# A change to a kernel

A Trainium2 kernel in raw Bass. Each change is traced through the code before it is run; then its result is given, and at the end why.

## The inputs

From the reference program:

~~~python
D_MODEL = 1024
BATCH = 1
SEQ = 256
DEPTH = 2
ATT_HEADS = 4
D_ATT = D_MODEL // 2
ATT_DV = D_ATT // ATT_HEADS
ATT_DK = ATT_DV // 2
CC_CH = D_MODEL // 4
CC_GROUPS = 4
CC_K = 31
SC_CH = D_MODEL // 4
SC_K = 3
D_MIX = D_ATT + CC_CH + SC_CH
Q_COLS = ATT_HEADS * 2 * ATT_DK
K_COLS = ATT_HEADS * 2 * ATT_DK
V_COLS = ATT_HEADS * ATT_DV
CC_COLS = 2 * CC_CH
SC_COLS = 3 * SC_CH
D_IN = Q_COLS + K_COLS + V_COLS + CC_COLS + SC_COLS
D_FF = ((8 * D_MODEL // 3 + 255) // 256) * 256
MEM_LEN = 256
XA_HEADS = 4
XA_HD = D_MODEL // XA_HEADS
Q_BLOCK = 128
EPS = 1e-6
kernel_name = "hymba_style_diffattn_conformer_shortconv_hybrid"
_drawn_inputs = setup_inputs
def setup_inputs(seed: int = 0) -> dict:
    key = jax.random.key(seed)
    ks = iter(jax.random.split(key, 40))
    def nrm(shape, scale):
        return jax.random.normal(next(ks), shape, jnp.float32) * scale
    def gain(shape):
        return 1.0 + nrm(shape, 0.02)
    L, D, F = DEPTH, D_MODEL, D_FF
    return {
        "x": nrm((BATCH, SEQ, D), 1.0),
        "mem": nrm((BATCH, MEM_LEN, D), 1.0),
        "ffn1_norm": gain((L, D)),
        "ffn1_w_gate": nrm((L, D, F), D ** -0.5),
        "ffn1_w_up": nrm((L, D, F), D ** -0.5),
        "ffn1_w_down": nrm((L, F, D), F ** -0.5),
        "mix_norm": gain((L, D)),
        "w_in": nrm((L, D, D_IN), D ** -0.5),
        "lam_q1": nrm((L, ATT_DK), 0.1),
        "lam_k1": nrm((L, ATT_DK), 0.1),
        "lam_q2": nrm((L, ATT_DK), 0.1),
        "lam_k2": nrm((L, ATT_DK), 0.1),
        "diff_subln": gain((L, ATT_DV)),
        "cc_dw": nrm((L, CC_K, CC_CH), CC_K ** -0.5),
        "cc_dw_b": nrm((L, CC_CH), 0.01),
        "cc_ln_g": gain((L, CC_CH)),
        "cc_ln_b": nrm((L, CC_CH), 0.01),
        "sc_dw": nrm((L, SC_K, SC_CH), SC_K ** -0.5),
        "w_out": nrm((L, D_MIX, D), D_MIX ** -0.5),
        "xa_norm": gain((L, D)),
        "mem_norm": gain((L, D)),
        "xa_wq": nrm((L, D, XA_HEADS * XA_HD), D ** -0.5),
        "xa_wkv": nrm((L, D, 2 * XA_HEADS * XA_HD), D ** -0.5),
        "xa_wo": nrm((L, XA_HEADS * XA_HD, D), D ** -0.5),
        "ffn2_norm": gain((L, D)),
        "ffn2_w_gate": nrm((L, D, F), D ** -0.5),
        "ffn2_w_up": nrm((L, D, F), D ** -0.5),
        "ffn2_w_down": nrm((L, F, D), F ** -0.5),
        "final_norm": gain((D,)),
    }
def setup_inputs(seed=0):
    import zlib
    import numpy as np
    out = dict(_drawn_inputs(seed))
    spreads = {}
    factors = {'ffn1_norm': 3.739,
     'lam_q1': 3.103,
     'lam_k2': 2.801,
     'diff_subln': 4.854,
     'cc_dw_b': 7.347,
     'cc_ln_g': 6.607,
     'cc_ln_b': 8.0,
     'xa_norm': 8.0,
     'mem_norm': 8.0,
     'ffn2_norm': 6.05,
     'final_norm': 2.745}
    for name, (base, spread) in spreads.items():
        noise = np.random.default_rng([zlib.crc32(name.encode()), seed]).standard_normal(out[name].shape)
        drawn = base * np.exp(spread * noise) if base else spread * noise
        out[name] = __import__('jax').numpy.asarray(drawn.astype(out[name].dtype))
    for name, factor in factors.items():
        out[name] = (out[name] * factor).astype(out[name].dtype)
    return out
~~~

## The kernel

This version passes the check below. Parts that the changes do not touch are left out, as marked.

~~~python
from contextlib import ExitStack
import concourse.bass as bass
from concourse import mybir
F32 = mybir.dt.float32
F32R = mybir.dt.float32r
BF16 = mybir.dt.bfloat16
ALU = mybir.AluOpType
ACT = mybir.ActivationFunctionType
AX_X = mybir.AxisListType.X
P = 128
EPS = 1e-6
NORMS = ("ffn1_norm", "mix_norm", "xa_norm", "ffn2_norm", "mem_norm")
D, T, L, F = 1024, 256, 2, 2816
HEADS, DK, DV = 4, 64, 128
CC, KC, KS = 256, 31, 3
XH, XD = 4, 256
KD = D // P
TT = T // P
N = 512
CF = N // 2
STEPS = F // CF
# ... lines 22 to 28 stand in the diff
B_IN = B_FFN1 + FFN_BLOCKS
B_KV = B_IN + 11
B_OUT = B_KV + 8
B_Q = B_OUT + 4
B_O = B_Q + 4
B_FFN2 = B_O + 4
# ... lines 35 to 58 left out
        self.sem, self.order, self.n, self.next = sem, {e: i for i, e in enumerate(events)}, len(events), 0
        assert len(self.order) == self.n
    def one(self, event):
        assert self.order[event] == self.next % self.n, event
        self.next += 1
        return 1
    def at(self, layer, event):
        return layer * self.n + self.order[event] + 1
def hymba_kernel(nc, x_d, mem_d, memT_d, w_d, par_d, const_d, fin_d, out_d):
    ctx = ExitStack()
    with ctx:
        def sb(name, shape, dt=F32):
            return ctx.enter_context(nc.sbuf_tensor(name, shape, dt))
        def sem(name):
            return ctx.enter_context(nc.semaphore(name))
        def signals(name, events):
            return Signals(sem(name), events)
# ... lines 76 to 85 left out
        const = sb("const", [P, NCONST])
        ident = const[:, K_ID:K_ID + P]
        mean_w = const[:, K_MEAN:K_MEAN + P]
# ... lines 89 to 97 stand in the diff
        nrinv = sb("nrinv", [P, TT])
        ssm = sb("ssm", [P, TT])
        rmem = sb("rmem", [P, TT])
        junk = sb("junk", [P, D], BF16)
        zqk = sb("zqk", [P, 2, TT, N])
        qkT = sb("qkT", [P, 2 * HEADS, T])
# ... lines 104 to 107 left out
        gbc = sb("gbc", [P, TT, N])
        gch = sb("gch", [P, TT, CC])
        sig = sb("sig", [P, TT, CC])
        u_pad = sb("u_pad", [P, 2, KC - 1 + T])
        s_pad = sb("s_pad", [P, 2, KS - 1 + T])
        gbT = sb("gbT", [P, 2, T])
        on_sb = sb("on_sb", [P, TT, HEADS, DV])
        acc = sb("acc", [P, 2, T])
# ... lines 116 to 122 stand in the diff
        probT = sb("probT", [P, 2, 2, P])
        o_sb = gch[:, :, :].rearrange("p t c -> p (t c)").rearrange("p (h d) -> p h d", h=HEADS)
        sg = sig
        h_sb = u_sb
        kx = sb("kx", [P, TT, D])
        m_raw = kx[:, :, :].rearrange("p t n -> p (t n)").rearrange("p (k m) -> p k m", k=KD)
        vx = sb("vx", [P, TT, D])
        kxT = sb("kxT", [P, KD, T])
        e_x = e_sb[:, :, 0, :]
        o_x = s_sb
# ... lines 133 to 139 stand in the diff
        lam2 = sb("lam2", [P, 2])
        elam = sb("elam", [P, 2])
        lam = sb("lam", [P, 1])
        gsub = sb("gsub", [P, 1])
        fing = gbc[:, :, :].rearrange("p t n -> p (t n)")
        y = vx
        G = [ctx.enter_context(nc.psum_tensor(f"G{i}", [P, N], F32)) for i in range(4)]
        DB = [ctx.enter_context(nc.psum_tensor(f"D{i}", [P, N], F32)) for i in range(4)]
        s_x = [sem("x_loaded0"), sem("x_loaded1")]
# ... lines 149 to 160 left out
        s_rmem = sem("rmem_ready")
        s_ssm = sem("ssm_ready")
        s_xup = sem("x_updated")
# ... lines 164 to 173 left out
        s_hlo = sem("hT_lo_ready")
        s_gained = sem("x_times_final_gain")
# ... lines 176 to 192 stand in the diff
            + ["sso1", "on1", "oT0", "oT1"])
        att_pool = signals("att_pool", ["ro0", "ro1"])
        def steps(*parts):
            return [f"{name}{s + d}" for s in range(10) for name, d in parts if 0 <= s + d < 8]
        xa_pe = signals("xa_pe", ["hqT0", "S0"] + steps(("pT", 0), ("S", 1), ("pv", -1), ("oT", -2)) + ["hqT1"])
        xa_act = signals("xa_act", ["hq0", "hqT0", "exp0", "hq1"] + steps(("pT", 0), ("exp", 1), ("o", -1), ("oT", -2))
                         + ["hqT1"])
        xa_dve = signals("xa_dve", ["max0"] + steps(("rden", 0), ("max", 1), ("oT", -2)))
        for s_ in (xa_pe, xa_act):
            order = sorted(s_.order, key=s_.order.get)
# ... lines 203 to 209 stand in the diff
        SCALE = DK ** -0.5
        XSCALE = XD ** -0.5
        SLOPES = [2.0 ** (-8.0 * (h + 1) / HEADS) for h in range(HEADS)]
        def width(i):
            return (PIECES[i][1] - PIECES[i][0]) * N if i < len(PIECES) else BLOCK
# ... lines 215 to 230 left out
        def _(sp):
# ... lines 232 to 236 left out
            with sp.Fori(0, L) as l:
# ... lines 238 to 242 left out
                sp.dma_start(vx[:, :, :], mem_d.rearrange("(t p) n -> p t n", p=P)).then_inc(s_mem, 16)
# ... lines 244 to 248 left out
                sp.wait_ge(s_fin[t], 1)
                sp.dma_start(out_d[tok(t), :], y[:, t, :]).then_inc(s_out, 16)
# ... lines 251 to 275 stand in the diff
                last.then_inc(s_rinv, 1)
            product = kxT[:, 0:2, :]
            def taps(out, src, weights_at, n, ks, event):
                table = par[:, weights_at:weights_at + 2 * n].rearrange("p (c j) -> p c j", c=2)
                for j in ks:
                    w = table[:, :, j:j + 1].to_broadcast([P, 2, T])
                    last = nc.gpsimd.tensor_tensor(out if j == ks[0] else product, src[:, :, j:j + T], w, ALU.mult)
                    if j != ks[0]:
                        pool.drain()
                        last = nc.gpsimd.tensor_tensor(out, out, product, ALU.add)
                    if event is not None and j == ks[-1]:
                        last.then_inc(conv_pool.sem, conv_pool.one(event))
                    pool.drain()
            with pool.Fori(0, L) as l:
# ... lines 290 to 296 stand in the diff
                taps(acc_end, u_pad, C_CCW, KC, range(TAPS_V, KC), "acc")
                pool.wait_ge(conv_act.sem, conv_act.at(l, "gbT"))
                taps(accs[:, :, :], s_pad, C_SCW, KS, range(KS), None)
                nc.gpsimd.tensor_tensor(accs[:, :, :], accs[:, :, :], gbT[:, :, :], ALU.mult
# ... lines 301 to 307 stand in the diff
            norm(L, 0)
        @block.scalar
        def _(act):
            A = nc.scalar.activation
            def split(l, i, j=0):
                act.wait_ge(s_blk, l * NB + 2 * SLOTS * j + i + 1)
                s, W = i % SLOTS, width(i)
                act.wait_ge(w_in[s], 16 * (l * ROUNDS + 2 * j + i // SLOTS + 1))
                A(w_hi[:, s, 0:W], w_raw[:, s, 0:W], ACT.Copy).then_inc(s_hi, 1)
            def norm_start(l, phase, splits):
                for k in range(KD):
                    if k in splits:
                        split(l, splits[k])
                    act.wait_ge(s_xT, l * 32 + phase * 8 + k + 1)
                    if k >= 6:
                        act.wait_ge(s_alo, l * 32 + phase * 8 + k - 1)
                    A(a_hi[:, k, :], xT(k), ACT.Copy, scale=gain(NORMS[phase], k)).then_inc(s_ahi, 1)
# ... lines 325 to 333 stand in the diff
                act.wait_ge(s_blk, SLOTS + l * NB + (B_FFN1, B_FFN2)[f] + 6 * j + (3 * c + 1 if c else 2))
                for t in range(TT):
                    A(sg[:, t, :], G[2 * (c % 2) + t][:, 0:CF], ACT.Silu, scale=rinv[:, t:t + 1]
# ... lines 337 to 341 left out
            def memory_hi(l):
                act.wait_ge(s_mraw, 16 * l + 16)
                for k in range(KD):
                    last = A(m_hi[:, k, :], m_raw[:, k, :], ACT.Copy, scale=gain("mem_norm", k))
                last.then_inc(mm_.sem, mm_.one("hi"))
                for t in range(TT):
# ... lines 348 to 362 stand in the diff
                def step(j, c):
                    n = base + 3 * c
# ... lines 365 to 381 left out
            def mixer(l):
                norm_start(l, 1, {4: B_IN + 2})
                squares(l, 1, 0)
                squares(l, 1, 1)
                act.wait_ge(att_dve.sem, att_dve.at(l, "lam2"))
                A(elam[:, :], lam2[:, :], ACT.Exp).then_inc(att_act.sem, att_act.one("elam"))
# ... lines 388 to 395 stand in the diff
                  ).then_inc(conv_act.sem, conv_act.one("uT"))
                split(l, B_IN + 4)
                act.wait_ge(s_blk, SLOTS + l * NB + B_IN + 4)
                for t in range(TT):
                    last = A(gbc[:, t, :], G[2 + t][:, :], ACT.Copy, scale=rinv[:, t:t + 1])
                last.then_inc(conv_act.sem, conv_act.one("gbc"))
                split(l, B_IN + 5)
                split(l, B_IN + 6)
                act.wait_ge(conv_pe.sem, conv_pe.at(l, "sT"))
                A(s_pad[:, :, KS - 1:], DB[1][:, :].rearrange("p (c t) -> p c t", c=2), ACT.Copy
                  ).then_inc(conv_act.sem, conv_act.one("sT"))
                act.wait_ge(conv_pe.sem, conv_pe.at(l, "gbT"))
                A(gbT[:, :, :], DB[2][:, :].rearrange("p (c t) -> p c t", c=2), ACT.Copy
                  ).then_inc(conv_act.sem, conv_act.one("gbT"))
                split(l, B_IN + 7)
                for w, name in enumerate("qk"):
# ... lines 412 to 414 left out
                    last.then_inc(att_act.sem, att_act.one(name))
                    split(l, B_IN + 8 + 2 * w)
                    for b in range(2):
                        act.wait_ge(att_pe.sem, att_pe.at(l, f"{name}T{b}"))
                        last = A(qkT[:, 4 * w + 2 * b:4 * w + 2 * b + 2, :],
                                 DB[(3, 0, 1, 2)[2 * w + b]][:, :].rearrange("p (h t) -> p h t", h=2), ACT.Copy)
                    last.then_inc(att_act.sem, att_act.one(f"{name}T"))
# ... lines 422 to 426 left out
                last.then_inc(att_act.sem, att_act.one("v"))
                act.wait_ge(s_rmem, l + 1)
                def exp(u):
                    W = P * (u // HEADS + 1)
                    act.wait_ge(att_dve.sem, att_dve.at(l, f"max{u}"))
                    for c in range(2):
                        last = A(e_sb[:, u % 2, c, 0:W], s_sb[:, c, 0:W], ACT.Exp, scale=SCALE,
                                 bias=nmx[:, u % 2, c:c + 1], accum_out=den[:, u % 2, c:c + 1])
                    last.then_inc(att_act.sem, att_act.one(f"exp{u}"))
                def o_copy(t):
                    act.wait_ge(att_pe.sem, att_pe.at(l, f"pv{HEADS * t + HEADS - 1}"))
                    if t:
                        act.wait_ge(att_dve.sem, att_dve.at(l, "on0"))
                    A(o_sb[:, :, :], G[3][:, :].rearrange("p (h d) -> p h d", h=HEADS), ACT.Copy
                      ).then_inc(att_act.sem, att_act.one(f"o{t}"))
                exp(0)
                for u in units:
# ... lines 444 to 450 stand in the diff
                        act.wait_ge(conv_pool.sem, conv_pool.at(l, "sc"))
# ... lines 452 to 465 stand in the diff
                        for t in range(TT):
# ... lines 467 to 472 stand in the diff
                def kx_copy(ch):
                    act.wait_ge(att_pe.sem, att_pe.at(l, f"kx{ch}"))
                    for b in range(2):
                        last = A(kxT[:, 4 * ch + 2 * b:4 * ch + 2 * b + 2, :],
                                 G[b][:, :].rearrange("p (h t) -> p h t", h=2), ACT.Copy)
                    last.then_inc(att_act.sem, att_act.one(f"kx{ch}"))
                def o_hi(t):
                    act.wait_ge(att_pe.sem, att_pe.at(l, f"oT{t}"))
                    A(a_hi[:, A_ATT:, tok(t)], G[2 + t][:, :].rearrange("p (h t) -> p h t", h=HEADS), ACT.Copy,
                      scale=gsub[:, 0:1]).then_inc(att_act.sem, att_act.one(f"oT{t}"))
# ... lines 483 to 490 left out
            def cross(l):
# ... lines 492 to 495 left out
                def hq_copy(ch):
                    act.wait_ge(s_blk, SLOTS + l * NB + B_Q + 2 * ch + 2)
                    for t in range(TT):
                        last = A(hq[:, t, ch * N:(ch + 1) * N], G[2 * ch + t][:, :], ACT.Copy,
                                 scale=rinv[:, t:t + 1])
# ... lines 501 to 507 left out
                def exp(u):
                    act.wait_ge(xa_dve.sem, xa_dve.at(l, f"max{u}"))
                    A(e_x[:, u % 2, :], G[0][:, 0:T], ACT.Exp, scale=XSCALE, bias=nmx[:, u % 2, 0:1],
                      accum_out=den[:, u % 2, 0:1]).then_inc(xa_act.sem, xa_act.one(f"exp{u}"))
                def oT_hi(u):
                    h, t = u // 2, u % 2
                    act.wait_ge(xa_pe.sem, xa_pe.at(l, f"oT{u}"))
                    A(a_hi[:, 2 * h:2 * h + 2, tok(t)], G[3][:, 0:T].rearrange("p (k t) -> p k t", k=2),
                      ACT.Copy).then_inc(xa_act.sem, xa_act.one(f"oT{u}"))
                def probT_copy(u):
                    act.wait_ge(xa_pe.sem, xa_pe.at(l, f"pT{u}"))
                    A(probT[:, u % 2, :, :], G[1][:, 0:T].rearrange("p (k t) -> p k t", k=2), ACT.Copy
                      ).then_inc(xa_act.sem, xa_act.one(f"pT{u}"))
# ... lines 521 to 533 stand in the diff
                        hqT_copy(1)
                    if u < 8:
                        probT_copy(u)
                    if u < 7:
                        exp(u + 1)
# ... lines 539 to 542 left out
                    if u in XA_SPLITS:
                        split(l, XA_SPLITS[u])
            act.dma_start(const[:, 0:P], const_d[:, 0:P]).then_inc(s_id, 16)
            for n in range(2):
                act.dma_start(x[:, :, n * N:(n + 1) * N],
# ... lines 548 to 562 stand in the diff
            A(y[:, 0, :], y[:, 0, :], ACT.Copy, scale=rinv[:, 0:1]).then_inc(s_fin[0], 1)
        @block.vector
        def _(dve):
            V = nc.vector
            def split(l, i, j=0):
                dve.wait_ge(s_hi, l * NB + 2 * SLOTS * j + i + 1)
                s, W = i % SLOTS, width(i)
                V.tensor_tensor(w_lo[:, s, 0:W], w_raw[:, s, 0:W], w_hi[:, s, 0:W].bitcast(F32), ALU.subtract
                                ).then_inc(s_lo, 1)
            def a_lo_part(l, phase, ks):
                for k in ks:
                    dve.wait_ge(s_ahi, l * 32 + phase * 8 + k + 1)
                    V.scalar_tensor_tensor(a_lo[:, k, :], xT(k), gain(NORMS[phase], k),
                                           a_hi[:, k, :].bitcast(F32), ALU.mult, ALU.subtract).then_inc(s_alo, 1)
            def x_update(n, factor):
                for t in range(TT):
                    xs = x[:, t, n * N:(n + 1) * N]
                    V.scalar_tensor_tensor(xs, DB[2 * n + t][:, :], factor, xs, ALU.mult, ALU.add
                                           ).then_inc(s_xup, 1)
            def first_half(l, phase, factor):
                dve.wait_ge(s_half, l * 4 + phase + 1)
                x_update(0, factor)
# ... lines 585 to 590 left out
            def hidden(l, f, j, c):
                dve.wait_ge(s_rinv, l * 4 + 3 * f + 1)
                for t in range(TT):
                    dve.wait_ge(s_silu, l * 4 * STEPS + f * 2 * STEPS + 4 * j + 2 * c + t + 1)
                    V.scalar_tensor_tensor(h_sb[:, t, :], G[2 * (c % 2) + t][:, CF:2 * CF], rinv[:, t:t + 1],
                                           sg[:, t, :], ALU.mult, ALU.mult).then_inc(s_h, 1)
# ... lines 597 to 600 left out
            def ffn(l, f):
                base = (B_FFN1, B_FFN2)[f]
# ... lines 603 to 619 left out
                if f == 0:
                    dve.wait_ge(mm_.sem, mm_.at(l, "hi"))
                    for k in range(KD):
                        last = V.scalar_tensor_tensor(m_lo[:, k, :], m_raw[:, k, :], gain("mem_norm", k),
                                                      m_hi[:, k, :].bitcast(F32), ALU.mult, ALU.subtract)
                    last.then_inc(mm_.sem, mm_.one("lo"))
                step(PAIRS, 2)
# ... lines 627 to 636 stand in the diff
                    x_update(1, 0.5)
            def mixer(l):
                for i in range(2):
                    q, k = C_LAM + 2 * i * DK, C_LAM + (2 * i + 1) * DK
                    last = V.scalar_tensor_tensor(lamj[:, i, :], par[:, q:q + DK], 1.0, par[:, k:k + DK],
                                                  ALU.mult, ALU.mult, accum_out=lam2[:, i:i + 1])
                last.then_inc(att_dve.sem, att_dve.one("lam2"))
                V.tensor_scalar(gsub[:, :], col(C_SUB), col(C_REST), None, ALU.mult)
                dve.wait_ge(att_act.sem, att_act.at(l, "elam"))
# ... lines 646 to 656 stand in the diff
                last.then_inc(conv_dve.sem, conv_dve.one("u"))
                split(l, B_IN + 3)
                def taps(ks):
                    for j in ks:
                        for c in range(2):
                            w = col(C_CCW + c * KC + j)
                            src = u_pad[:, c, j:j + T]
                            if j == 0:
                                V.tensor_scalar(acc[:, c, :], src, w, col(C_CCB + c), ALU.mult, ALU.add)
                            else:
                                V.scalar_tensor_tensor(acc[:, c, :], src, w, acc[:, c, :], ALU.mult, ALU.add)
                        dve.drain()
                split(l, B_IN + 4)
                dve.wait_ge(conv_act.sem, conv_act.at(l, "uT"))
                taps(range(0, 3))
                split(l, B_IN + 5)
                taps(range(3, 6))
                dve.wait_ge(conv_act.sem, conv_act.at(l, "gbc"))
                dve.wait_ge(s_blk, SLOTS + l * NB + B_IN + 5)
                for t in range(TT):
                    last = V.scalar_tensor_tensor(gch[:, t, :], G[t][:, 0:CC], rinv[:, t:t + 1],
                                                  gbc[:, t, CC:2 * CC], ALU.mult, ALU.mult)
# ... lines 679 to 687 stand in the diff
                    dve.wait_ge(att_pe.sem, att_pe.at(l, f"S{u}"))
                    if u:
                        dve.wait_ge(att_act.sem, att_act.at(l, f"exp{u - 1}"))
                    dist = const[:, K_DIST + t * T:K_DIST + t * T + W]
                    for c in range(2):
                        V.scalar_tensor_tensor(s_sb[:, c, 0:W], dist, -SLOPES[h] / SCALE, DB[c][:, 0:W],
                                               ALU.mult, ALU.add)
                    dve.drain()
                    V.reduce_max(mx[:, :], s_sb[:, :, 0:W], AX_X)
                    dve.drain()
                    V.tensor_scalar(nmx[:, u % 2, :], mx[:, :], -SCALE, None, ALU.mult
                                    ).then_inc(att_dve.sem, att_dve.one(f"max{u}"))
# ... lines 700 to 706 stand in the diff
                    V.tensor_scalar(e_sb[:, u % 2, 1, 0:W], e_sb[:, u % 2, 1, 0:W], rden[:, 1:2], None, ALU.mult)
                    dve.drain()
                    if u:
                        dve.wait_ge(att_pe.sem, att_pe.at(l, f"aT{u - 1}"))
                    V.scalar_tensor_tensor(prob[:, 0:W], e_sb[:, u % 2, 0, 0:W], rden[:, 0:1],
                                           e_sb[:, u % 2, 1, 0:W], ALU.mult, ALU.subtract
                                           ).then_inc(att_dve.sem, att_dve.one(f"a{u}"))
                def o_squares(t):
                    dve.wait_ge(att_act.sem, att_act.at(l, f"o{t}"))
                    for h in range(HEADS):
                        last = V.scalar_tensor_tensor(on_sb[:, t, h, :], o_sb[:, h, :], 1.0, o_sb[:, h, :],
                                                      ALU.mult, ALU.mult, accum_out=sso[:, t, h:h + 1])
                    last.then_inc(att_dve.sem, att_dve.one(f"sso{t}"))
                def o_norm(t):
                    dve.wait_ge(att_pool.sem, att_pool.at(l, f"ro{t}"))
# ... lines 722 to 733 stand in the diff
                                        ).then_inc(conv_dve.sem, conv_dve.one("acc"))
                        dve.drain()
                    if u == 4:
                        dve.wait_ge(conv_pe.sem, conv_pe.at(l, "mean"))
                        for c in range(2):
                            V.tensor_tensor(acc[:, c, :], acc[:, c, :], DB[2][:, 0:T], ALU.subtract)
                        dve.drain()
                        V.tensor_tensor(sq[:, :, :], acc[:, :, :], acc[:, :, :], ALU.mult
                                        ).then_inc(conv_dve.sem, conv_dve.one("sq"))
# ... lines 743 to 745 left out
                    if u == 5:
                        o_norm(0)
                        dve.wait_ge(conv_act.sem, conv_act.at(l, "schi"))
                        V.tensor_tensor(a_lo[:, A_SC:A_SC + 2, :], accs[:, :, :],
                                        a_hi[:, A_SC:A_SC + 2, :].bitcast(F32), ALU.subtract
# ... lines 751 to 771 stand in the diff
                V.tensor_tensor(a_lo[:, A_CC:A_CC + 2, :], acc[:, :, :],
                                a_hi[:, A_CC:A_CC + 2, :].bitcast(F32), ALU.subtract
                                ).then_inc(conv_dve.sem, conv_dve.one("cclo"))
                def o_lo(t):
                    dve.wait_ge(att_act.sem, att_act.at(l, f"oT{t}"))
# ... lines 777 to 781 left out
                o_norm(1)
                o_lo(0)
# ... lines 784 to 791 stand in the diff
                split(l, B_O)
                def row_max(u):
                    dve.wait_ge(xa_pe.sem, xa_pe.at(l, f"S{u}"))
                    V.reduce_max(mx[:, u % 2:u % 2 + 1], G[0][:, 0:T], AX_X)
                    dve.drain()
                    V.tensor_scalar(nmx[:, u % 2, 0:1], mx[:, u % 2:u % 2 + 1], -XSCALE, None, ALU.mult
                                    ).then_inc(xa_dve.sem, xa_dve.one(f"max{u}"))
                def oT_lo(u):
                    h, t = u // 2, u % 2
                    dve.wait_ge(xa_act.sem, xa_act.at(l, f"oT{u}"))
                    V.tensor_tensor(a_lo[:, 2 * h:2 * h + 2, tok(t)],
                                    G[3][:, 0:T].rearrange("p (k t) -> p k t", k=2),
# ... lines 804 to 821 stand in the diff
            dve.sem_inc(s_xup, FIRST)
            dve.wait_ge(s_init, 1)
            with dve.Fori(0, L) as l:
# ... lines 825 to 830 left out
            dve.drain()
            for t in range(TT):
                V.tensor_tensor(y[:, t, :], x[:, t, :], fing, ALU.mult).then_inc(s_gained, 1)
            dve.drain()
            dve.wait_ge(s_rinv, 4 * L + 1)
            V.tensor_scalar(y[:, 1, :], y[:, 1, :], rinv[:, 1:2], None, ALU.mult).then_inc(s_fin[1], 1)
        @block.tensor
        def _(pe):
# ... lines 839 to 872 left out
            def last_down(l, i, hi, lo, ks, phase):
                whi, wlo = weights(l, i)
                for c in range(2):
                    for n, k in enumerate(ks):
                        w = slice(n * D + c * N, n * D + (c + 1) * N)
                        for t in range(TT):
                            if (c, n, t) == (1, 1, 1):
                                pe.wait_ge(s_xup, FIRST + l * 16 + phase * 4 + 2)
# ... lines 881 to 894 left out
            def first_blocks(l, i, phase):
                def second_half():
                    pe.wait_ge(s_xup, FIRST + l * 16 + phase * 4)
# ... lines 898 to 914 left out
            def ffn(l, f):
                base = (B_FFN1, B_FFN2)[f]
# ... lines 917 to 945 left out
            def mixer(l):
# ... lines 947 to 952 left out
                pe.wait_ge(conv_act.sem, conv_act.at(l, "gbc"))
# ... lines 954 to 959 left out
                pe.wait_ge(att_act.sem, att_act.at(l, "q"))
# ... lines 961 to 963 left out
                pe.wait_ge(conv_act.sem, conv_act.at(l, "gbT"))
                pe.wait_ge(att_act.sem, att_act.at(l, "k"))
                transpose_pairs(lambda t, i: zqk[:, 1, t, i * P:(i + 1) * P], [DB[1], DB[2]], att_pe, ["kT0", "kT1"])
                wide(l, B_IN + 10, a_hi, a_lo, G[2:4], range(4, 8))
                def S(u):
# ... lines 969 to 975 left out
                    last.then_inc(att_pe.sem, att_pe.one(f"S{u}"))
                def aT(u):
# ... lines 978 to 980 left out
                    last.then_inc(att_pe.sem, att_pe.one(f"aT{u}"))
                def pv(u):
                    t, h = u // HEADS, u % HEADS
                    pe.wait_ge(att_act.sem, att_act.at(l, f"aT{u}"))
                    if u == HEADS:
                        pe.wait_ge(att_act.sem, att_act.at(l, "o0"))
# ... lines 987 to 989 left out
                    last.then_inc(att_pe.sem, att_pe.one(f"pv{u}"))
                pe.wait_ge(att_act.sem, att_act.at(l, "kT"))
                S(0)
                pe.wait_ge(mm_.sem, mm_.at(l, "lo"))
                def moment(event, src, bank):
                    if event == "mean":
                        pe.wait_ge(att_act.sem, att_act.at(l, "kv1"))
                    pe.wait_ge(conv_dve.sem, conv_dve.at(l, {"mean": "acc", "var": "sq"}[event]))
# ... lines 998 to 1001 left out
                for u in units:
                    if u in (4, 6):
                        pe.wait_ge(att_act.sem, att_act.at(l, f"kv{u // 2 - 2}"))
                    if u == 6:
                        pe.wait_ge(conv_act.sem, conv_act.at(l, "std"))
# ... lines 1007 to 1010 left out
                    if u == 0:
                        pe.wait_ge(att_act.sem, att_act.at(l, "v"))
# ... lines 1013 to 1020 left out
                def kx_transposes(ch):
                    transpose_pairs(lambda t, i: kx[:, t, (4 * ch + i) * P:(4 * ch + i + 1) * P], [G[0], G[1]],
                                    att_pe, [None, f"kx{ch}"])
                def o_transposes(t):
                    pe.wait_ge(att_dve.sem, att_dve.at(l, f"on{t}"))
# ... lines 1026 to 1035 stand in the diff
                o_transposes(1)
                pe.wait_ge(att_act.sem, att_act.at(l, "kx0"))
                kx_transposes(1)
                pe.wait_ge(att_dve.sem, att_dve.at(l, "oT1"))
# ... lines 1040 to 1042 left out
            def cross(l):
                pe.wait_ge(att_act.sem, att_act.at(l, "kx1"))
# ... lines 1045 to 1060 left out
                def pT(u):
                    pe.wait_ge(xa_act.sem, xa_act.at(l, f"exp{u}"))
# ... lines 1063 to 1102 left out
            pe.wait_ge(s_x[0], 16)
            x_transposes(range(4))
            pe.wait_ge(s_x[1], 16)
# ... lines 1106 to 1120 left out
    at = 0
# ... lines 1122 to 1197 left out
~~~

## The check

Each version is built for the chip and then run in the instruction-level simulator with its race detector on. The run must end, and the outputs must be finite and agree with the reference within bounds. A version can fail by a data race, a semaphore race, a deadlock, NaN or inf, wrong values, a read of memory that it has not written, or a refusal by the build. The simulator fills memory that was never written with NaN and refuses most reads of bytes that still belong to an earlier tile.

## Change 1, to the kernel above

~~~diff
--- before.py
+++ after.py
@@ -22,7 +22,7 @@
 PAIRS = (STEPS - 3) // 2
 BLOCK = 2048
 SLOTS = 3
-FIRST = 3
+FIRST = 4
 FFN_BLOCKS = 3 * STEPS
 PIECES = ((0, 1), (1, 2), (2, 4))
 B_FFN1 = len(PIECES) - 1
@@ -89,9 +89,9 @@
         par = sb("par", [P, NPAR])
         zeros = sb("zeros", [P, N], BF16)
         half = sb("half", [P, 8])
-        over_d = sb("over_d", [P, 8])
         over_dv = sb("over_dv", [P, 8])
-        eps = sb("eps", [P, 1])
+        eps = sb("eps", [P, 8])
+        one = sb("one", [P, 1])
         ssq = sb("ssq", [P, 2, TT])
         var = sb("var", [P, TT])
         rinv = sb("rinv", [P, TT])
@@ -116,7 +116,7 @@
         accs = sb("accs", [P, 2, T])
         acc_end = on_sb[:, 1, :, :].rearrange("p h d -> p (h d)").rearrange("p (c t) -> p c t", c=2)
         sq = sig
-        rstd = sb("rstd", [P, T])
+        std = sb("std", [P, T])
         s_sb = sb("s_sb", [P, 2, T])
         e_sb = sb("e_sb", [P, 2, 2, T])
         prob = sb("prob", [P, T])
@@ -133,7 +133,7 @@
         mx = sb("mx", [P, 2])
         nmx = sb("nmx", [P, 2, 2])
         den = sb("den", [P, 2, 2])
-        rden = sb("rden", [P, 2])
+        rden = sb("rden", [P, 4])
         sso = sb("sso", [P, TT, HEADS])
         varo = sb("varo", [P, TT, HEADS])
         ro = sb("ro", [P, TT, HEADS])
@@ -176,17 +176,17 @@
         s_fin = [sem("final_ready0"), sem("final_ready1")]
         mm_ = signals("mem_ready", ["hi", "lo"])
         conv_pe = signals("conv_pe", ["uT", "sT", "gbT", "mean", "var"])
-        conv_act = signals("conv_act", ["ecg", "uT", "gbc", "sT", "gbT", "std", "schi", "esilu", "cchi"])
+        conv_act = signals("conv_act", ["sig", "uT", "gbc", "sT", "gbT", "std", "schi", "sigmoid", "cchi"])
         conv_dve = signals("conv_dve", ["u", "gch", "acc", "sq", "sclo", "norm", "cc", "cclo"])
         conv_pool = signals("conv_pool", ["acc", "sc"])
         units = range(TT * HEADS)
         att_pe = signals("att_pe", ["qT0", "qT1", "kT0", "kT1", "S0", "S1"] + [
             f"{e}{u + d}" for u in units for e, d in (("pv", -1), ("aT", 0), ("S", 2))
-            if 0 <= u + d < len(units) and f"{e}{u + d}" != "pv7"] + ["pv7", "kx0", "oT0", "oT1", "kx1"])
+            if 0 <= u + d < len(units) and f"{e}{u + d}" != "pv7"] + ["kx0", "pv7", "oT0", "oT1", "kx1"])
         att_act = signals("att_act", ["elam", "q", "qT", "k", "kT", "v", "exp0"] + [
             e for u in units for e in
-            ([f"exp{u + 1}"] if u + 1 < len(units) else []) + [f"aT{u}"] + (["o0"] if u == 4 else [])
-            + ([f"kv{u // 2}"] if u % 2 else [])] + ["o1", "kx0", "oT0", "oT1", "kx1"])
+            ([f"exp{u + 1}"] if u + 1 < len(units) else []) + ([f"kv{u // 2}"] if u % 2 else [])
+            + [f"aT{u}"] + (["o0"] if u == 4 else [])] + ["o1", "kx0", "oT0", "oT1", "kx1"])
         att_dve = signals("att_dve", ["lam2", "lam", "max0"] + [
             e for u in units for e in
             [f"a{u}"] + ([f"max{u + 1}"] if u + 1 < len(units) else []) + (["sso0"] if u == 4 else []) + (["on0"] if u == 5 else [])]
@@ -203,7 +203,7 @@
             order.remove("hqT1")
             order.insert(order.index("pT1"), "hqT1")
             s_.order = {e: i for i, e in enumerate(order)}
-        XA_SPLITS = {1: B_O + 1, 3: B_O + 2, 5: B_O + 3, 7: B_FFN2, 9: B_FFN2 + 1}
+        XA_SPLITS = {4: B_O + 2, 6: B_O + 3, 8: B_FFN2, 9: B_FFN2 + 1}
         XA_BLOCKS = {4: 0, 6: 1, 8: 2}
         TAPS_V = 18
         TAPS_V = 18
@@ -251,25 +251,23 @@
             sp.wait_ge(s_out, 16 * TT)
         @block.gpsimd
         def _(pool):
-            def rsqrt(out, sum_sq, v, scale, n):
-                nc.gpsimd.tensor_tensor(v, sum_sq, scale[:, 0:n], ALU.mult)
-                pool.drain()
-                nc.gpsimd.tensor_scalar(v, v, EPS, None, ALU.add)
+            def rsqrt(out, mean_sq, v, n):
+                nc.gpsimd.tensor_tensor(v, mean_sq, eps[:, 0:n], ALU.add)
                 pool.drain()
                 return nc.gpsimd.tensor_tensor(out, v, half[:, 0:n], ALU.pow)
             nc.gpsimd.memset(half[:, :], -0.5)
-            nc.gpsimd.memset(over_d[:, :], 1.0 / D)
             nc.gpsimd.memset(over_dv[:, :], 1.0 / DV)
             nc.gpsimd.memset(zeros[:, :], 0.0)
             nc.gpsimd.memset(u_pad[:, :, :], 0.0)
             nc.gpsimd.memset(s_pad[:, :, :], 0.0)
+            nc.gpsimd.memset(one[:, :], 1.0)
             nc.gpsimd.memset(eps[:, :], EPS).then_inc(s_init, 1)
             pool.drain()
             def norm(l, phase):
                 pool.wait_ge(s_ssq, l * 4 + phase + 1)
                 nc.gpsimd.tensor_tensor(var[:, :], ssq[:, 0, :], ssq[:, 1, :], ALU.add)
                 pool.drain()
-                last = rsqrt(rinv[:, :], var[:, :], var[:, :], over_d, TT)
+                last = rsqrt(rinv[:, :], var[:, :], var[:, :], TT)
                 if phase == 1:
                     pool.drain()
                     last = nc.gpsimd.tensor_scalar(nrinv[:, :], rinv[:, :], -1.0, None, ALU.mult)
@@ -290,7 +288,7 @@
                 norm(l, 0)
                 pool.drain()
                 pool.wait_ge(s_ssm, l + 1)
-                rsqrt(rmem[:, :], ssm[:, :], var[:, :], over_d, TT).then_inc(s_rmem, 1)
+                rsqrt(rmem[:, :], ssm[:, :], var[:, :], TT).then_inc(s_rmem, 1)
                 pool.drain()
                 norm(l, 1)
                 pool.wait_ge(conv_act.sem, conv_act.at(l, "uT"))
@@ -301,7 +299,9 @@
                                         ).then_inc(conv_pool.sem, conv_pool.one("sc"))
                 for t in range(TT):
                     pool.wait_ge(att_dve.sem, att_dve.at(l, f"sso{t}"))
-                    rsqrt(ro[:, t, :], sso[:, t, :], varo[:, t, :], over_dv, HEADS
+                    nc.gpsimd.tensor_tensor(varo[:, t, :], sso[:, t, :], over_dv[:, 0:HEADS], ALU.mult)
+                    pool.drain()
+                    rsqrt(ro[:, t, :], varo[:, t, :], varo[:, t, :], HEADS
                           ).then_inc(att_pool.sem, att_pool.one(f"ro{t}"))
                 norm(l, 2)
                 norm(l, 3)
@@ -325,9 +325,9 @@
             def squares(l, phase, n):
                 for t in range(TT):
                     act.drain()
-                    if t == 0:
-                        act.wait_ge(s_xup, FIRST + l * 16 + phase * 4 - 2 * (1 - n))
-                    last = A(junk[:, 0:N], x[:, t, n * N:(n + 1) * N], ACT.Square, accum_out=ssq[:, n, t:t + 1])
+                    act.wait_ge(s_xup, FIRST + l * 16 + phase * 4 - 3 + 2 * n + t)
+                    last = A(junk[:, 0:N], x[:, t, n * N:(n + 1) * N], ACT.Square, scale=D ** -0.5,
+                             accum_out=ssq[:, n, t:t + 1])
                 if n == 1:
                     last.then_inc(s_ssq, 1)
             def silu(l, f, j, c):
@@ -348,15 +348,12 @@
                     act.drain()
                     if t == 0:
                         act.wait_ge(s_mem, 16 * l + 16)
-                    last = A(junk[:, :], vx[:, t, :], ACT.Square, accum_out=ssm[:, t:t + 1])
+                    last = A(junk[:, :], vx[:, t, :], ACT.Square, scale=D ** -0.5, accum_out=ssm[:, t:t + 1])
                 last.then_inc(s_ssm, 1)
             def ffn(l, f):
                 base = (B_FFN1, B_FFN2)[f]
-                if f == 0:
-                    norm_start(l, 0, {0: 0, 1: 1, 2: 2, 4: 3, 6: 4})
-                else:
-                    norm_start(l, 3, {4: base + 2})
-                    squares(l, 3, 0)
+                norm_start(l, 3 * f, {4: base + 2} if f else {0: 0, 1: 1, 2: 2, 4: 3, 6: 4})
+                squares(l, 3 * f, 0)
                 squares(l, 3 * f, 1)
                 act.wait_ge(s_rinv, l * 4 + 3 * f + 1)
                 silu(l, f, 0, 0)
@@ -388,8 +385,11 @@
                 act.wait_ge(s_rinv, l * 4 + 2)
                 act.wait_ge(s_blk, SLOTS + l * NB + B_IN + 2)
                 for t in range(TT):
-                    last = A(sig[:, t, :], G[t][:, CC:2 * CC], ACT.Exp, scale=nrinv[:, t:t + 1])
-                last.then_inc(conv_act.sem, conv_act.one("ecg"))
+                    A(sig[:, t, :], G[t][:, CC:2 * CC], ACT.Exp, scale=nrinv[:, t:t + 1])
+                act.drain()
+                A(sig[:, :, :], sig[:, :, :], ACT.Ln, bias=one[:, 0:1])
+                act.drain()
+                A(sig[:, :, :], sig[:, :, :], ACT.Exp, scale=-1.0).then_inc(conv_act.sem, conv_act.one("sig"))
                 split(l, B_IN + 3)
                 act.wait_ge(conv_pe.sem, conv_pe.at(l, "uT"))
                 A(u_pad[:, :, KC - 1:], DB[0][:, :].rearrange("p (c t) -> p c t", c=2), ACT.Copy
@@ -444,7 +444,7 @@
                     split(l, B_KV + u + 2)
                     if u == 5:
                         act.wait_ge(conv_pe.sem, conv_pe.at(l, "var"))
-                        A(rstd[:, :], DB[3][:, 0:T], ACT.Sqrt, bias=eps[:, 0:1]).then_inc(conv_act.sem, conv_act.one("std"))
+                        A(std[:, :], DB[3][:, 0:T], ACT.Sqrt, bias=eps[:, 0:1]).then_inc(conv_act.sem, conv_act.one("std"))
                     if u + 1 < len(units):
                         exp(u + 1)
                     if u == 5:
@@ -452,14 +452,11 @@
                         A(a_hi[:, A_SC:A_SC + 2, :], accs[:, :, :], ACT.Copy).then_inc(conv_act.sem, conv_act.one("schi"))
                     if u == 7:
                         act.wait_ge(conv_dve.sem, conv_dve.at(l, "norm"))
-                        A(sq[:, :, :], acc[:, :, :], ACT.Exp, scale=-1.0
-                          ).then_inc(conv_act.sem, conv_act.one("esilu"))
-                    act.wait_ge(att_pe.sem, att_pe.at(l, f"aT{u}"))
-                    kt = u // HEADS + 1
-                    A(probT[:, 0, 0:kt, :], G[2][:, 0:kt * P].rearrange("p (k t) -> p k t", k=kt), ACT.Copy
-                      ).then_inc(att_act.sem, att_act.one(f"aT{u}"))
-                    if u == 4:
-                        o_copy(0)
+                        A(sq[:, :, :], acc[:, :, :], ACT.Exp, scale=-1.0)
+                        act.drain()
+                        A(sq[:, :, :], sq[:, :, :], ACT.Ln, bias=one[:, 0:1])
+                        act.drain()
+                        A(sq[:, :, :], sq[:, :, :], ACT.Exp, scale=-1.0).then_inc(conv_act.sem, conv_act.one("sigmoid"))
                     if u % 2:
                         act.wait_ge(s_blk, SLOTS + l * NB + B_KV + u + 1)
                         ch = u // 2
@@ -467,6 +464,12 @@
                             last = A((kx, vx)[ch // 2][:, t, (ch % 2) * N:(ch % 2 + 1) * N], kv_banks(ch)[t][:, :],
                                      ACT.Copy, scale=rmem[:, t:t + 1])
                         last.then_inc(att_act.sem, att_act.one(f"kv{ch}"))
+                    act.wait_ge(att_pe.sem, att_pe.at(l, f"aT{u}"))
+                    kt = u // HEADS + 1
+                    A(probT[:, 0, 0:kt, :], G[2][:, 0:kt * P].rearrange("p (k t) -> p k t", k=kt), ACT.Copy
+                      ).then_inc(att_act.sem, att_act.one(f"aT{u}"))
+                    if u == 4:
+                        o_copy(0)
                 act.wait_ge(conv_dve.sem, conv_dve.at(l, "cc"))
                 A(a_hi[:, A_CC:A_CC + 2, :], acc[:, :, :], ACT.Copy).then_inc(conv_act.sem, conv_act.one("cchi"))
                 o_copy(1)
@@ -521,13 +524,14 @@
                 def o_copy(u):
                     act.wait_ge(xa_dve.sem, xa_dve.at(l, f"rden{u}"))
                     act.wait_ge(xa_pe.sem, xa_pe.at(l, f"pv{u}"))
-                    A(o_x[:, u % 2, :], G[2][:, 0:T], ACT.Copy, scale=rden[:, u % 2:u % 2 + 1]
+                    A(o_x[:, u % 2, :], G[2][:, 0:T], ACT.Copy, scale=rden[:, u % 4:u % 4 + 1]
                       ).then_inc(xa_act.sem, xa_act.one(f"o{u}"))
                 split(l, B_Q + 3)
                 hq_copy(0)
                 split(l, B_O)
                 hqT_copy(0)
                 exp(0)
+                split(l, B_O + 1)
                 hq_copy(1)
                 for u in range(10):
                     if u == 1:
@@ -548,15 +552,13 @@
                               x_d[:, n * N:(n + 1) * N].rearrange("(t p) n -> p t n", p=P)).then_inc(s_x[n], 16)
             act.dma_start(const[:, P:], const_d[:, P:]).then_inc(s_const, 16)
             act.wait_ge(s_init, 1)
-            act.wait_ge(s_x[0], 16)
-            squares(0, 0, 0)
             with act.Fori(0, L) as l:
                 act.wait_ge(s_par, 16 * l + 16)
                 ffn(l, 0)
                 mixer(l)
                 cross(l)
                 ffn(l, 1)
-                squares(l + 1, 0, 0)
+            squares(L, 0, 0)
             squares(L, 0, 1)
             act.wait_ge(s_gained, 1)
             act.wait_ge(s_rinv, 4 * L + 1)
@@ -627,10 +629,9 @@
                 if f == 0:
                     split(l, base + FFN_BLOCKS)
                 hidden_lo(l, f, PAIRS, 2, slot=1)
+                first_half(l, 3 * f, 0.5)
                 if f == 0:
                     split(l, base + FFN_BLOCKS + 1)
-                first_half(l, 3 * f, 0.5)
-                if f == 0:
                     second_half(l, 0, B_IN - 1, 0.5, B_IN + 2)
                 else:
                     dve.wait_ge(s_blk, SLOTS + l * NB + NB)
@@ -646,11 +647,7 @@
                 V.scalar_tensor_tensor(lam[:, :], elam[:, 0:1], col(C_INIT), elam[:, 1:2], ALU.add, ALU.subtract
                                        ).then_inc(att_dve.sem, att_dve.one("lam"))
                 dve.wait_ge(s_rinv, l * 4 + 2)
-                dve.wait_ge(conv_act.sem, conv_act.at(l, "ecg"))
-                V.tensor_scalar(sig[:, :, :], sig[:, :, :], 1.0, None, ALU.add)
-                dve.drain()
-                V.reciprocal(sig[:, :, :], sig[:, :, :])
-                dve.drain()
+                dve.wait_ge(conv_act.sem, conv_act.at(l, "sig"))
                 for t in range(TT):
                     last = V.scalar_tensor_tensor(u_sb[:, t, :], G[t][:, 0:CC], rinv[:, t:t + 1], sig[:, t, :],
                                                   ALU.mult, ALU.mult)
@@ -679,9 +676,10 @@
                 last.then_inc(conv_dve.sem, conv_dve.one("gch"))
                 split(l, B_IN + 6)
                 taps(range(6, 8))
-                for n in range(5):
+                for n in range(4):
                     split(l, B_IN + 7 + n)
                     taps(range(8 + 2 * n, 10 + 2 * n))
+                split(l, B_KV)
                 def scores(u):
                     t, h = u // HEADS, u % HEADS
                     W = P * (t + 1)
@@ -700,7 +698,7 @@
                 def combine(u):
                     W = P * (u // HEADS + 1)
                     dve.wait_ge(att_act.sem, att_act.at(l, f"exp{u}"))
-                    V.reciprocal(rden[:, :], den[:, u % 2, :])
+                    V.reciprocal(rden[:, 0:2], den[:, u % 2, :])
                     dve.drain()
                     V.tensor_scalar(rden[:, 1:2], rden[:, 1:2], lam[:, 0:1], None, ALU.mult)
                     dve.drain()
@@ -722,12 +720,14 @@
                     for h in range(HEADS):
                         last = V.tensor_scalar(on_sb[:, t, h, :], o_sb[:, h, :], ro[:, t, h:h + 1], None, ALU.mult)
                     last.then_inc(att_dve.sem, att_dve.one(f"on{t}"))
+                scores(0)
                 split(l, B_KV + 1)
-                scores(0)
                 for u in units:
                     combine(u)
                     if u + 1 < len(units):
                         scores(u + 1)
+                    if u < TAPS_V - 16:
+                        taps([16 + u])
                     if u == 3:
                         dve.wait_ge(conv_pool.sem, conv_pool.at(l, "acc"))
                         V.tensor_tensor(acc[:, :, :], acc[:, :, :], acc_end, ALU.add
@@ -751,21 +751,17 @@
                                         ).then_inc(conv_dve.sem, conv_dve.one("sclo"))
                     if u == 6:
                         dve.wait_ge(conv_act.sem, conv_act.at(l, "std"))
-                        V.reciprocal(rstd[:, :], rstd[:, :])
+                        V.reciprocal(std[:, :], std[:, :])
                         dve.drain()
                         for c in range(2):
-                            V.tensor_tensor(acc[:, c, :], acc[:, c, :], rstd[:, :], ALU.mult)
+                            V.tensor_tensor(acc[:, c, :], acc[:, c, :], std[:, :], ALU.mult)
                         dve.drain()
                         for c in range(2):
                             last = V.tensor_scalar(acc[:, c, :], acc[:, c, :], col(C_LNG + c), col(C_LNB + c),
                                                    ALU.mult, ALU.add)
                         last.then_inc(conv_dve.sem, conv_dve.one("norm"))
                     if u == 7:
-                        dve.wait_ge(conv_act.sem, conv_act.at(l, "esilu"))
-                        V.tensor_scalar(sq[:, :, :], sq[:, :, :], 1.0, None, ALU.add)
-                        dve.drain()
-                        V.reciprocal(sq[:, :, :], sq[:, :, :])
-                        dve.drain()
+                        dve.wait_ge(conv_act.sem, conv_act.at(l, "sigmoid"))
                         V.tensor_tensor(acc[:, :, :], acc[:, :, :], sq[:, :, :], ALU.mult
                                         ).then_inc(conv_dve.sem, conv_dve.one("cc"))
                 dve.wait_ge(conv_act.sem, conv_act.at(l, "cchi"))
@@ -784,8 +780,8 @@
                 split(l, B_OUT + 3)
                 o_lo(1)
                 split(l, B_Q)
+                first_half(l, 1, 1.0)
                 split(l, B_Q + 1)
-                first_half(l, 1, 1.0)
                 second_half(l, 1, B_OUT + 3, 1.0, B_Q + 2)
             def cross(l):
                 split(l, B_Q + 3)
@@ -804,18 +800,20 @@
                                     a_hi[:, 2 * h:2 * h + 2, tok(t)].bitcast(F32), ALU.subtract
                                     ).then_inc(xa_dve.sem, xa_dve.one(f"oT{u}"))
                 row_max(0)
+                split(l, B_O + 1)
                 for u in range(10):
                     if u < 8:
                         dve.wait_ge(xa_act.sem, xa_act.at(l, f"exp{u}"))
-                        V.reciprocal(rden[:, u % 2:u % 2 + 1], den[:, u % 2, 0:1]
+                        V.reciprocal(rden[:, u % 4:u % 4 + 1], den[:, u % 2, 0:1]
                                      ).then_inc(xa_dve.sem, xa_dve.one(f"rden{u}"))
                     if u < 7:
                         row_max(u + 1)
                     if u >= 2:
                         oT_lo(u - 2)
-                    if u in XA_SPLITS:
+                    if u < 9 and u in XA_SPLITS:
                         split(l, XA_SPLITS[u])
                 first_half(l, 2, 1.0)
+                split(l, XA_SPLITS[9])
                 second_half(l, 2, B_O + 3, 1.0, B_FFN2 + 2)
             lamj = v_sb[:, 0, 0:2 * DK].rearrange("p (a k) -> p a k", a=2)
             dve.sem_inc(s_lo, SLOTS)
@@ -1026,10 +1024,11 @@
                     for h in range(HEADS):
                         last = TR(G[2 + t][:, h * P:(h + 1) * P], on_sb[:, t, h, :], ident)
                     last.then_inc(att_pe.sem, att_pe.one(f"oT{t}"))
+                pe.wait_ge(att_act.sem, att_act.at(l, "kv2"))
+                kx_transposes(0)
                 pe.wait_ge(conv_dve.sem, conv_dve.at(l, "sclo"))
                 pe.wait_ge(att_act.sem, att_act.at(l, "kv3"))
                 out(0, between=lambda: pv(7))
-                kx_transposes(0)
                 o_transposes(0)
                 pe.wait_ge(conv_dve.sem, conv_dve.at(l, "cclo"))
                 out(1)
~~~

### Trace

**Step 1. The hunks in order.**
- `FIRST` 3→4: base of `s_xup`.
- `over_d` goes; `eps` becomes [P,8]; `one` [P,1] is new; `rstd`→`std`; `rden` becomes [P,4].
- Events: `ecg`→`sig`, `esilu`→`sigmoid`; `kx0` before `pv7` in `att_pe`; `kv` before `aT` in `att_act`.
- `XA_SPLITS` becomes {4,6,8,9}.
- Pool: `rsqrt` loses its scale and adds `eps`; `varo` is scaled outside it.
- ACT: `squares` scales by D**-0.5 and waits per `t`; phase 0's first half moves into `ffn`; the sigmoid is Exp, Ln, Exp; `kv` copies go before `aT`; `split(l, B_O + 1)` moves; `s_x[0]` wait goes.
- DVE: splits move around `first_half`; reciprocals go; taps 16 and 17 enter the unit loop; `scores(0)` precedes `split(l, B_KV + 1)`; `rden` indexed `u % 4`.
- PE: `kx_transposes(0)` moves before `out(0)`, behind `kv2`.

**Step 2. `s_xup` counts.** The wait is `FIRST + l * 16 + phase * 4 - 3 + 2 * n + t`. At l=0, phase 0 it asks 1, 2, 3, 4, and `dve.sem_inc(s_xup, FIRST)` supplies 4. At phase 1, n=0, t=0 it asks 4+1=5, the first increment of `x_update(0, …)`; n=1, t=1 asks 8, the fourth. Phase 3 of l=1, n=1, t=1 asks 4+16+12=32, and `squares(L, 0, 1)` ends at 36=4+32, the total. DVE alone appears as incrementer. Each wait names exactly the update of the piece that is read.

**Step 3. Is x loaded when `squares(0, 0, 0)` reads it?** The initial 4 says nothing of the DMA, and `act.wait_ge(s_x[0], 16)` is gone. However, `norm_start(l, 3 * f, …)` now runs first and waits `s_xT` up to 8. PE makes its first transposes, `x_transposes(range(4))`, after `pe.wait_ge(s_x[0], 16)`, and the rest only after `pe.wait_ge(s_x[1], 16)` as well. The increment site of `s_xT` is not printed, but `A(a_hi[:, k, :], xT(k), …)` depends on those transposes. Both halves have landed before the read.

**Step 4. `ssq` and `junk`.** Each square is preceded by `act.drain()`. In layer 1, phase 0 overwrites `ssq` after ACT has passed phase 3's `s_rinv` wait, which follows Pool's read. The final increment sits on n=1, t=1, with earlier squares drained. No stale statistic is left.

**Step 5. Norm arithmetic.** (x·D^-0.5)² summed gives the mean, so the lost `over_d` is accounted for, in `ssm` too. `rsqrt` adds `eps[:, 0:n]` (n=2 or 4, width 8), drains, and raises to -0.5. `varo` is sso/128, drained, then the same. `eps` is drained after its memset on Pool.

**Step 6. Who writes `one` before ACT reads it?** Pool's memset of `one` precedes that of `eps`, which carries `s_init`. The Trainium skill's GPSIMD page has each core start instruction N+1 after its own share of N, and completion needs all eight cores; so `s_init` covers `one`. ACT waits `s_init` before its loop.

**Step 7. The gate sigmoid.** Exp(-z), drain, Ln(·+1), drain, Exp(-·) gives 1/(1+e^-z). The increment `sig` is on the last, and DVE waits it before reading `sig` and `G[t][:, 0:CC]`; ACT's reads of those banks have finished by then. For `sq`, acc is about 6.6 times a unit normal, so e^30 is about 1e13 and no overflow follows; for large positive values Ln gives 0 and Exp gives 1. `sq` is overwritten after `norm`, which follows `std`, which follows PE's `var` read. ACT names `one("sigmoid")`, DVE waits the same name.

**Step 8. Does `kv` before `aT` deadlock?** At u=1 ACT waits `B_KV + 2` blocks before it copies `probT`. PE needs ACT's `aT1` only in `pv(1)`, which the event list puts in PE's trip 2. PE's block code in the loop is not printed; the guards `kv{u // 2 - 2}` at u=4 and 6 fit one block per trip. At u=7, `kv3` waits eight blocks, and `pv(7)`, which needs `aT7`, stands after the loop. PE's trip 6 waits `kv1` and `std`, both earlier in ACT. ACT's order `exp{u+1}`, `kv`, `aT`, `o0` equals the new list, so `one` asserts hold.

**Step 9. `kx_transposes(0)` early.** It reads kx columns 0 to 511, written by `kv0`, and writes G[0], G[1]. The body of `kv_banks` is unprinted; `mean` in DB[2] waits `kv1` and `var` is in DB[3], which places odd chunks there and leaves G[0], G[1] to even ones. `kv2` is then the last reader, and that is what PE waits for. ACT's strict FIFO puts `kv0` before it. `pv(7)` goes to G[3], and `kx_transposes(1)` waits `kx0` from ACT. The event order is now kx0, pv7, oT0, as in the code. ACT's `product` alias in kxT was finished by `sc`, which ACT awaited at u=5.

**Step 10. Taps.** 0–2, 3–5, 6–7, then n=0..3 gives 8–15, and u=0, 1 give 16 and 17. `acc_end` starts at 18 and is added at u=3. `taps` ends in a drain. Splits B_IN+7..+10, then B_KV, then B_KV+1 keep their sequence; `scores(0)` needs S0 alone.

**Step 11. Cross splits.** ACT: B_Q+3, B_O, B_O+1 (after `exp(0)`), then +2, +3, B_FFN2, +1 at u=4, 6, 8, 9. DVE has the same order. B_O+1 needs block B_Q+2 consumed, less than `hq_copy(1)` asks next. B_O+3 at u=6 needs B_O, which `XA_BLOCKS` places at PE's trip 4; B_FFN2+1 at u=9 needs B_O+2, trip 8. PE's B_O+3 needs a lo part made at DVE's u=6, so `first_half` can run before the last split.

**Step 12. The other moved `first_half` calls.** In `ffn` the awaited block is B_IN-1 and the deferred split B_IN+1; in `mixer` B_OUT+3 and B_Q+1. The deferred block is later than the one awaited, so neither closes a cycle.

**Step 13. `rden[u % 4]`.** The column of u was last read by `o_copy(u-4)`, in ACT's step u-3, before `exp(u)` in step u-1, which DVE waits. `combine` now takes `rden[:, 0:2]`, matching `den`'s two columns. A [P,1] scale is legal.

**Step 14. Weighing.** No fault has been met. The riskiest new access is PE's early write of G[0], G[1], closed by `pe.wait_ge(att_act.sem, att_act.at(l, "kv2"))`; next is the unguarded-looking read of x, closed by `norm_start`. The residual doubt lies in unprinted PE loop lines. The forecast is a pass.

Verdict before the run: it passes the check (chance of passing: 89 in 100).

### Result

The version passed the check.

## Why change 1 passed

A near version failed with a data race:

~~~text
RaceCondition: Single-core race (core 0)
WRITE(rden) without proper synchronization with prior op READ(rden) which is Activation instruction #227, but this WRITE is only synchronized with Activation instructions through #226.
Prior Instruction I-1129 : ACT Activation wait:S[xa_pe]>=R[Activation_tmp_1126] out=[dt.float32@s_sb_set:[[512, 128], [1, 256]]] in=[dt.float32@G2_set:[[512, 128], [1, 256]], 0, dt.float32@rden_set:[[2, 128], [1, 1]], 0] func=ActivationFunctionType.Copy  update:S[xa_act]++1
Current Instruction I-2201 : DVE Reciprocal wait:S[xa_act]>=R[DVE_tmp_2198] out=[dt.float32@rden_set:[[2, 128], [1, 1]]] in=[dt.float32@den_set:[[4, 128], [1, 1]]]  update:S[xa_dve]++1
~~~

From that version to this one:

~~~diff
--- before.py
+++ after.py
@@ -134,5 +134,5 @@
         nmx = sb("nmx", [P, 2, 2])
         den = sb("den", [P, 2, 2])
-        rden = sb("rden", [P, 2])
+        rden = sb("rden", [P, 4])
         sso = sb("sso", [P, TT, HEADS])
         varo = sb("varo", [P, TT, HEADS])
@@ -525,5 +525,5 @@
                     act.wait_ge(xa_dve.sem, xa_dve.at(l, f"rden{u}"))
                     act.wait_ge(xa_pe.sem, xa_pe.at(l, f"pv{u}"))
-                    A(o_x[:, u % 2, :], G[2][:, 0:T], ACT.Copy, scale=rden[:, u % 2:u % 2 + 1]
+                    A(o_x[:, u % 2, :], G[2][:, 0:T], ACT.Copy, scale=rden[:, u % 4:u % 4 + 1]
                       ).then_inc(xa_act.sem, xa_act.one(f"o{u}"))
                 split(l, B_Q + 3)
@@ -699,5 +699,5 @@
                     W = P * (u // HEADS + 1)
                     dve.wait_ge(att_act.sem, att_act.at(l, f"exp{u}"))
-                    V.reciprocal(rden[:, :], den[:, u % 2, :])
+                    V.reciprocal(rden[:, 0:2], den[:, u % 2, :])
                     dve.drain()
                     V.tensor_scalar(rden[:, 1:2], rden[:, 1:2], lam[:, 0:1], None, ALU.mult)
@@ -805,5 +805,5 @@
                     if u < 8:
                         dve.wait_ge(xa_act.sem, xa_act.at(l, f"exp{u}"))
-                        V.reciprocal(rden[:, u % 2:u % 2 + 1], den[:, u % 2, 0:1]
+                        V.reciprocal(rden[:, u % 4:u % 4 + 1], den[:, u % 2, 0:1]
                                      ).then_inc(xa_dve.sem, xa_dve.one(f"rden{u}"))
                     if u < 7:
~~~

The weak place is `rden` in `cross`. By the `xa_act` event list, ACT's step u signals `exp{u+1}`, then `o{u-1}`, then `oT{u-2}`. DVE writes `rden` for u after waiting only for `exp{u}`, which ACT issues before `o_copy(u-2)`.

With two columns that copy reads the very column being overwritten. The near version's message shows it: the Reciprocal, waiting on `xa_act`, is covered through Activation #226, while the Copy reading `rden` is #227. The trip is not named; u=2 is likely. From u=3 on, DVE's previous trip has waited in `oT_lo(u - 3)` for an `oT` signalled after `o{u-2}`.

In the old kernel u=2 was likely protected by `XA_SPLITS` key 1. DVE's split at trip 1 waited on `s_hi` from ACT's split at the end of step 1, after `o_copy(0)` by the event order. The change drops that key.

`rden[:, u % 4:u % 4 + 1]`, in both the write and the read, restores safety. The previous reader of a column is now `o_copy(u-4)`, in ACT's step u-3, ahead of `exp(u)` in step u-1. The ordering rule comes from the code, the need for it from the message.

The trace in hindsight. The forecast was right. Step 13 decided it: it named `o_copy(u-4)` in step u-3 and `exp(u)` in step u-1, and both recount correctly.

One remark in step 9 is false: `product`, the alias in `kxT`, is Pool's scratch in `taps`, not ACT's. The ordering it draws still holds, since ACT waits for `sc` before `kx_copy` writes `kxT`. 

Step 14 ranked the early write of G[0], G[1] as riskiest; the near run points to `rden` instead. Step 11 checked the split order but did not observe that dropping key 1 also removed a wait between ACT and DVE.

Step 9 inferred the body of `kv_banks`, step 3 the `s_xT` increment, and steps 8, 11 and 12 parts of PE's loops and `s_half`, all left out. The pass settles these doubts for the simulator only; a chip run was not run.

To carry over. When a change moves or removes a step that two engines share, such as a weight split, check which buffer reuse its wait was ordering, and trace the first trips, before the loop's later waits begin. Count the buffer's columns against the reader that follows the signal the writer waits for.
